# Attention phase: the two heads of a pair interleaved per column block, with score and transpose banks doubled

A Trainium2 kernel in raw Bass, reviewed for correctness before it was run.

## The reference

~~~python
import jax
import jax.numpy as jnp
from jax import lax
import numpy as np
D_MODEL = 1024
BATCH = 1
SEQ = 512
DEPTH = 2
GRID_W = 64
CTX_LEN = 256
N_MIXERS = 2
N_CONV_LAYERS = (DEPTH + 1) // 2
N_NA_LAYERS = DEPTH // 2
CONV_WIDTH = 31
NA_HEADS = 16
NA_HEAD_DIM = D_MODEL // NA_HEADS
NA_KH = 8
NA_KW = 16
NA_KB_W = 2 * NA_KW
NA_NCB = GRID_W // NA_KW
D_FF = ((8 * D_MODEL // 3 + 127) // 128) * 128
FFN_CONV_WIDTH = 3
N_MOD = 6
RMS_EPS = 1e-6
LN_EPS = 1e-5
NEG_INF = -1e30
kernel_name = 'hybrid_conv_natten_dit_block'
def rms_norm(x, g):
    xf = x.astype(jnp.float32)
    y = xf * lax.rsqrt(jnp.mean(xf * xf, axis=-1, keepdims=True) + RMS_EPS)
    return (y * g.astype(jnp.float32)).astype(x.dtype)
def layer_norm(x, g, b):
    xf = x.astype(jnp.float32)
    xc = xf - jnp.mean(xf, axis=-1, keepdims=True)
    y = xc * lax.rsqrt(jnp.mean(xc * xc, axis=-1, keepdims=True) + LN_EPS)
    return (y * g.astype(jnp.float32) + b.astype(jnp.float32)).astype(x.dtype)
def depthwise_conv(x, w):
    width = w.shape[0]
    pad = width // 2
    return lax.conv_general_dilated(
        x, w[:, None, :].astype(x.dtype), window_strides=(1,),
        padding=[(pad, width - 1 - pad)], dimension_numbers=('NWC', 'WIO', 'NWC'),
        feature_group_count=x.shape[-1])
def ada_mod(cond, w, b):
    m = jax.nn.silu(cond) @ w + b
    return jnp.split(m[..., None, :], N_MOD, axis=-1)
def modulate(h, shift, scale):
    return h * (1 + scale) + shift
def conformer_conv(h, w_pw1, b_pw1, w_dw, b_dw, ln_g, ln_b, w_pw2, b_pw2):
    u = h @ w_pw1 + b_pw1
    a, g = jnp.split(u, 2, axis=-1)
    u = a * jax.nn.sigmoid(g)
    u = depthwise_conv(u, w_dw) + b_dw
    u = jax.nn.silu(layer_norm(u, ln_g, ln_b))
    return u @ w_pw2 + b_pw2
def conv_ffn(h, w_up, w_dw, b_dw, w_down):
    u = h @ w_up
    gate, val = jnp.split(u, 2, axis=-1)
    gate = depthwise_conv(gate, w_dw) + b_dw
    return (jax.nn.gelu(gate) * val) @ w_down
def na_column_tables():
    qcol = np.arange(GRID_W).reshape(NA_NCB, NA_KW)
    kstart = np.clip(np.arange(NA_NCB) * NA_KW - NA_KW // 2, 0, GRID_W - NA_KB_W)
    kcol = kstart[:, None] + np.arange(NA_KB_W)[None, :]
    c0 = np.clip(qcol - NA_KW // 2, 0, GRID_W - NA_KW)
    kc = kcol[:, None, :]
    in_win = (kc >= c0[:, :, None]) & (kc < c0[:, :, None] + NA_KW)
    rel_idx = np.clip(kc - qcol[:, :, None] + NA_KW - 1, 0, 2 * NA_KW - 2)
    return kcol, in_win, rel_idx
def na_mixer(a_lat, a_ctx, w_qkv, w_o, rpb, with_ctx_queries):
    b, n, d = a_lat.shape
    rows = n // GRID_W
    kh = min(NA_KH, rows)
    scale = NA_HEAD_DIM ** -0.5
    qkv = (a_lat @ w_qkv).reshape(b, rows, GRID_W, 3, NA_HEADS, NA_HEAD_DIM)
    q_grid, k_grid, v_grid = qkv[..., 0, :, :], qkv[..., 1, :, :], qkv[..., 2, :, :]
    kv_c = (a_ctx @ w_qkv[:, d:]).reshape(b, a_ctx.shape[1], 2, NA_HEADS, NA_HEAD_DIM)
    k_c, v_c = kv_c[..., 0, :, :], kv_c[..., 1, :, :]
    kcol, in_win, rel_idx = na_column_tables()
    rpb_cols = jnp.where(jnp.asarray(in_win)[None, None],
                         rpb.astype(jnp.float32)[:, :, rel_idx], NEG_INF)
    n_loc = kh * NA_KB_W
    def attend_row(r):
        r0 = jnp.clip(r - kh // 2, 0, rows - kh)
        k_slab = lax.dynamic_slice_in_dim(k_grid, r0, kh, axis=1)[:, :, kcol]
        v_slab = lax.dynamic_slice_in_dim(v_grid, r0, kh, axis=1)[:, :, kcol]
        q_row = lax.dynamic_index_in_dim(q_grid, r, axis=1, keepdims=False).reshape(
            b, NA_NCB, NA_KW, NA_HEADS, NA_HEAD_DIM)
        row_rel = r0 + jnp.arange(kh) - r + (NA_KH - 1)
        bias = jnp.transpose(jnp.take(rpb_cols, row_rel, axis=1), (0, 2, 3, 1, 4))
        s_loc = jnp.einsum('bnqhd,bknjhd->bhnqkj', q_row, k_slab,
                           preferred_element_type=jnp.float32) * scale + bias
        s_ctx = jnp.einsum('bnqhd,bchd->bhnqc', q_row, k_c,
                           preferred_element_type=jnp.float32) * scale
        s = jnp.concatenate([s_loc.reshape(b, NA_HEADS, NA_NCB, NA_KW, n_loc), s_ctx], axis=-1)
        p = jax.nn.softmax(s, axis=-1).astype(v_grid.dtype)
        p_loc = p[..., :n_loc].reshape(b, NA_HEADS, NA_NCB, NA_KW, kh, NA_KB_W)
        o = (jnp.einsum('bhnqkj,bknjhd->bnqhd', p_loc, v_slab)
             + jnp.einsum('bhnqc,bchd->bnqhd', p[..., n_loc:], v_c))
        return o.reshape(b, GRID_W, d)
    o_lat = lax.map(attend_row, jnp.arange(rows))
    y_lat = jnp.moveaxis(o_lat, 0, 1).reshape(b, n, d) @ w_o
    y_ctx = None
    if with_ctx_queries:
        q_c = (a_ctx @ w_qkv[:, :d]).reshape(b, a_ctx.shape[1], NA_HEADS, NA_HEAD_DIM)
        s = jnp.einsum('bqhd,bkhd->bhqk', q_c, k_c, preferred_element_type=jnp.float32) * scale
        p = jax.nn.softmax(s, axis=-1).astype(v_c.dtype)
        y_ctx = jnp.einsum('bhqk,bkhd->bqhd', p, v_c).reshape(b, a_ctx.shape[1], d) @ w_o
    return y_lat, y_ctx
def setup_inputs(seed: int = 0) -> dict:
    key = jax.random.key(seed)
    ks = iter(jax.random.split(key, 32))
    D, F = D_MODEL, D_FF
    def nrm(shape, s):
        return jax.random.normal(next(ks), shape, jnp.float32) * s
    def gain(shape):
        return 1.0 + nrm(shape, 0.05)
    return {
        'x': nrm((BATCH, SEQ, D), 1.0),
        'c': nrm((BATCH, D), 1.0),
        'ctx': nrm((BATCH, CTX_LEN, D), 1.0),
        'c_ctx': nrm((D,), 1.0),
        'mod_w': nrm((DEPTH, D, N_MOD * D), 0.5 * D ** -0.5),
        'mod_b': nrm((DEPTH, N_MOD * D), 0.02),
        'mix_pre_g': gain((DEPTH, D)),
        'mix_post_g': gain((DEPTH, D)),
        'ffn_pre_g': gain((DEPTH, D)),
        'ffn_post_g': gain((DEPTH, D)),
        'cv_w_pw1': nrm((N_CONV_LAYERS, D, 2 * D), D ** -0.5),
        'cv_b_pw1': nrm((N_CONV_LAYERS, 2 * D), 0.02),
        'cv_w_dw': nrm((N_CONV_LAYERS, CONV_WIDTH, D), CONV_WIDTH ** -0.5),
        'cv_b_dw': nrm((N_CONV_LAYERS, D), 0.02),
        'cv_ln_g': gain((N_CONV_LAYERS, D)),
        'cv_ln_b': nrm((N_CONV_LAYERS, D), 0.02),
        'cv_w_pw2': nrm((N_CONV_LAYERS, D, D), D ** -0.5),
        'cv_b_pw2': nrm((N_CONV_LAYERS, D), 0.02),
        'na_w_qkv': nrm((N_NA_LAYERS, D, 3 * D), D ** -0.5),
        'na_w_o': nrm((N_NA_LAYERS, D, D), D ** -0.5),
        'na_rpb': nrm((N_NA_LAYERS, NA_HEADS, 2 * NA_KH - 1, 2 * NA_KW - 1), 0.5),
        'ffn_w_up': nrm((DEPTH, D, 2 * F), D ** -0.5),
        'ffn_w_dw': nrm((DEPTH, FFN_CONV_WIDTH, F), FFN_CONV_WIDTH ** -0.5),
        'ffn_b_dw': nrm((DEPTH, F), 0.02),
        'ffn_w_down': nrm((DEPTH, F, D), F ** -0.5),
    }
def reference(x, c, ctx, c_ctx, mod_w, mod_b, mix_pre_g, mix_post_g, ffn_pre_g, ffn_post_g,
              cv_w_pw1, cv_b_pw1, cv_w_dw, cv_b_dw, cv_ln_g, cv_ln_b, cv_w_pw2, cv_b_pw2,
              na_w_qkv, na_w_o, na_rpb, ffn_w_up, ffn_w_dw, ffn_b_dw, ffn_w_down):
    h_ctx = ctx
    for i in range(DEPTH):
        last = i == DEPTH - 1
        j = i // N_MIXERS
        use_na = (i % N_MIXERS) == 1
        sh1, sc1, g1, sh2, sc2, g2 = ada_mod(c, mod_w[i], mod_b[i])
        csh1, csc1, cg1, csh2, csc2, cg2 = ada_mod(c_ctx, mod_w[i], mod_b[i])
        a_lat = modulate(rms_norm(x, mix_pre_g[i]), sh1, sc1)
        need_ctx = use_na or not last
        a_ctx = modulate(rms_norm(h_ctx, mix_pre_g[i]), csh1, csc1) if need_ctx else None
        if use_na:
            y_lat, y_ctx = na_mixer(a_lat, a_ctx, na_w_qkv[j], na_w_o[j], na_rpb[j], not last)
        else:
            cv = (cv_w_pw1[j], cv_b_pw1[j], cv_w_dw[j], cv_b_dw[j],
                  cv_ln_g[j], cv_ln_b[j], cv_w_pw2[j], cv_b_pw2[j])
            y_lat = conformer_conv(a_lat, *cv)
            y_ctx = None if last else conformer_conv(a_ctx, *cv)
        x = x + g1 * rms_norm(y_lat, mix_post_g[i])
        ffn = (ffn_w_up[i], ffn_w_dw[i], ffn_b_dw[i], ffn_w_down[i])
        f_lat = conv_ffn(modulate(rms_norm(x, ffn_pre_g[i]), sh2, sc2), *ffn)
        x = x + g2 * rms_norm(f_lat, ffn_post_g[i])
        if not last:
            h_ctx = h_ctx + cg1 * rms_norm(y_ctx, mix_post_g[i])
            f_ctx = conv_ffn(modulate(rms_norm(h_ctx, ffn_pre_g[i]), csh2, csc2), *ffn)
            h_ctx = h_ctx + cg2 * rms_norm(f_ctx, ffn_post_g[i])
    return x
_drawn_inputs = setup_inputs
def setup_inputs(seed=0):
    import zlib
    import numpy as np
    out = dict(_drawn_inputs(seed))
    spreads = {}
    factors = {'mix_pre_g': 2.71,
     'mix_post_g': 2.726,
     'ffn_post_g': 2.815,
     'cv_b_pw1': 8.0,
     'cv_b_dw': 3.941,
     'cv_ln_g': 2.868,
     'cv_ln_b': 7.479,
     'cv_b_pw2': 4.441,
     'ffn_b_dw': 7.896}
    for name, (base, spread) in spreads.items():
        noise = np.random.default_rng([zlib.crc32(name.encode()), seed]).standard_normal(out[name].shape)
        drawn = base * np.exp(spread * noise) if base else spread * noise
        out[name] = jnp.asarray(drawn.astype(out[name].dtype))
    for name, factor in factors.items():
        out[name] = (out[name] * factor).astype(out[name].dtype)
    return out
~~~

## The kernel before

This version passed the check below.

Parts that the change does not touch are left out, as marked.

~~~python
from contextlib import ExitStack
import concourse.bass as bass
from concourse import mybir
F32 = mybir.dt.float32
F32R = mybir.dt.float32r
ALU = mybir.AluOpType
ACT = mybir.ActivationFunctionType
ds = bass.ds
P = 128
RING = 4
NEG_INF = -1e30
RMS_EPS = 1e-6
LN_EPS = 1e-5
GRID_W, NA_KH, NA_KW = 64, 8, 16
KB_W = 2 * NA_KW
LAT, CTX = "lat", "ctx"
def col_starts():
    return [min(max(n * NA_KW - NA_KW // 2, 0), GRID_W - KB_W) for n in range(GRID_W // NA_KW)]
class Phase:
    def __init__(self, name, kind, side, iters, kts, src, ring=RING, lo="pool", acc_evacs=0, width=P):
        self.name, self.kind, self.side, self.iters, self.kts, self.src = name, kind, side, iters, kts, src
        self.ring, self.lo, self.acc_evacs = ring, lo, acc_evacs
# ... lines 23 to 46 left out
def build(nc, x, ctx, mod_w, cv_w_pw1, cv_w_pw2, na_w_qkv, na_w_o, ffn_w_up, ffn_w_down, na_rpb,
          vectors, ident_in, mask_in, out):
    L, D = x.shape
    C = ctx.shape[0]
    N = {LAT: L, CTX: C}
    KD = D // P
    F = ffn_w_down.shape[1]
    KF = F // P
    MOD = 6 * KD
    TAPS = vectors["cv_w_dw"].shape[0] // KD
    PADC = TAPS // 2
    HEAD_D = 64
    NB = GRID_W // NA_KW
    SCALE = HEAD_D ** -0.5
    RPB_ROWS, RPB_COLS = na_rpb.shape[2], na_rpb.shape[3]
    RPB_HEAD = RPB_ROWS * RPB_COLS
    HEADS = na_rpb.shape[1]
    RUN = (NA_KH - 1) * RPB_COLS + NA_KW + KB_W
    STARTS = col_starts()
    WIN = NA_KH * KB_W
    OFFS = [STARTS[n] - NA_KW * n for n in range(NB)]
# ... lines 68 to 71 left out
    VT = (rows + P - 1) // P
    def w_cols(w, r0, kt, c, width=P):
        return w[r0:r0 + kt * P, ds(c, width)].rearrange("(k p) n -> p k n", p=P)
    CHUNK = 4 * P
    DOWN_K = [8, 7, 7]
    DOWN_R = [0, 8, 15]
# ... lines 78 to 115 left out
    INIT_EVACS = VT + 2 * KD
# ... lines 117 to 120 left out
    with stack:
        def sb(name, cols, dt=F32, on=stack):
            return on.enter_context(nc.sbuf_tensor(name, [P, cols], dt))
        def sem(name):
            return stack.enter_context(nc.semaphore(name))
        X = {LAT: sb("x_lat", KD * L), CTX: sb("x_ctx", KD * C)}
# ... lines 127 to 131 left out
        drv = sb("derived", 2 * 2 * 4 * KD)
        ident = sb("ident", P)
        ones = sb("ones", P)
        cond = sb("cond", 2 * KD)
        acc = {LAT: sb("feature_sum_lat", L), CTX: sb("feature_sum_ctx", C)}
        rowmax = [sb(f"row_max{i}", 1) for i in range(2)]
        negmax = [sb(f"neg_max{i}", 1) for i in range(2)]
        rowsum = [sb(f"row_sum{i}", 1) for i in range(2)]
        spacer, negmax_credit = sb("spacer", 1), sb("credit", 1)
        rowinv = [sb(f"row_inv{i}", 1) for i in range(2)]
        with ExitStack() as g:
            gate_in = [sb(f"gate_in{i}", L + 2, on=g) for i in range(1)]
            gate = [sb(f"gate{i}", L, on=g) for i in range(1)]
        with ExitStack() as g:
            sq = [sb(f"sq{i}", L, on=g) for i in range(2)]
        with ExitStack() as g:
            probs1 = sb("probs1", 512, on=g)
        ada_row = [sb(f"ada_row{i}", P) for i in range(2)]
        keep = sb("scratch_room", 2 * L + 8)
        Hhi, Hlo, Yh, SQ = {}, {}, {}, {}
        for side in (LAT, CTX):
            with ExitStack() as g:
                Hhi[side] = sb(f"h_hi_{side}", KD * N[side], F32R, on=g)
                Hlo[side] = sb(f"h_lo_{side}", KD * N[side], F32R, on=g)
            with ExitStack() as g:
                Yh[side] = sb(f"y_{side}", KD * N[side], on=g)
                SQ[side] = sb(f"squares_{side}", KD * N[side], on=g)
            sb(f"h_room_{side}", 2 * KD * N[side])
        with ExitStack() as g:
            tok = sb("x_by_token", (L + C) // P * D, on=g)
            vec_rows = sb("vector_rows", VT * P, on=g)
            rpb_rows = sb("rpb_rows", RPB_HEAD, on=g)
            rpb_back = sb("rpb_backwards", RPB_HEAD, on=g)
        UW = {s: N[s] + 2 * PADC for s in N}
# ... lines 166 to 181 left out
        with ExitStack() as g:
            Ghi[LAT] = sb("g_hi", KF * L, F32R, on=g)
            Glo[LAT] = sb("g_lo", KF * L, F32R, on=g)
        with ExitStack() as g:
            Ohi = sb("o_hi", KD * L, F32R, on=g)
            Olo = sb("o_lo", KD * L, F32R, on=g)
            qT = [sb(f"q{i}", L, on=g) for i in range(2)]
            kT = [sb(f"k{i}", L + C, on=g) for i in range(2)]
            vT = [sb(f"v{i}", NB * NA_KH * KB_W + C, on=g) for i in range(2)]
            vtok = [sb(f"v_by_token{i}", (2 * NB + 2) * P, on=g) for i in range(2)]
            bias = [sb(f"bias{i}", NB * 512, on=g) for i in range(2)]
            table = [sb(f"bias_table{i}", 2 * RUN, on=g) for i in range(1)]
            mask = sb("mask", NB * KB_W, on=g)
            scores = [sb(f"scores{i}", 512, on=g) for i in range(2)]
            probs = [sb("probs0", 512, on=g)]
            probsT = [sb(f"probs_t{i}", 512, on=g) for i in range(1)]
        probs.append(probs1)
        with ExitStack() as g:
            final = sb("final_by_token", L // P * D, on=g)
        sb("large_room", 2 * KF * L + 160)
        bank = [stack.enter_context(nc.psum_tensor(f"bank{i}", [P, 512], F32)) for i in range(8)]
        STAT, RINV = bank[4], bank[6]
        ADA_T = [bank[5], bank[7]]
        table_dram = nc.dram_tensor("padded_rpb", (NA_KW + na_rpb.shape[1] * RPB_HEAD + NA_KW,), F32,
                                    kind="Internal").ap()
        w_in = [sem(f"w_in{i}") for i in range(RING)]
        w_hi = sem("w_hi")
        w_lo = sem("w_lo")
        blk = sem("blk")
        evac = sem("evac")
        x_in, c_in, v_in, cst_in = sem("x_in"), sem("c_in"), sem("v_in"), sem("cst_in")
        rpb_in, pad_in, tab_in, mask_in_s = sem("rpb_in"), sem("pad_in"), sem("tab_in"), sem("mask_in")
        rpb_rev, rpb_out = sem("rpb_rev"), sem("rpb_out")
        zeros_s = sem("zeros")
        turned = sem("turned")
        ones_s = sem("ones_s")
        cond_s = sem("cond_s")
        row_out = sem("row_out")
# ... lines 220 to 255 left out
        def vcol(name, i):
            return vec[:, ds(at[name] + i, 1)]
        def window(ap, n, r0, r1):
            return ap.rearrange("p (r c) -> p r c", c=GRID_W)[:, r0:r1, STARTS[n]:STARTS[n] + KB_W]
        def mod_cols(side, layer, part):
            c0 = ((0 if side == LAT else 1) * 2 + layer) * MOD + part * KD
            return c0
        def drv_col0(side, layer, kind):
            return ((layer * 2 + (0 if side == LAT else 1)) * 4 + kind) * KD
        class Chain:
            def __init__(self, side, Y=None, gain=None, pre=None):
                self.side, self.Y, self.gain, self.pre, self.n = side, Y, gain, pre, N[side]
        def pre_of(side, layer, ffn):
# ... lines 269 to 297 left out
        up_pairs0 = {name: i * KF for i, name in enumerate(ups)}
        def loop(eng, ph, body, cuts=(), hooks=None, inside=None):
            hooks, inside = hooks or {}, inside or {}
            edges = sorted({0, *cuts, ph.iters - 1, ph.iters})
# ... lines 302 to 315 left out
        FFN_CUTS = (1, 5, 9)
        block = stack.enter_context(nc.Block())
        @block.sync
        def _(sp):
# ... lines 320 to 332 left out
            def tables(it, j, first):
                if not (first and j == 0):
                    sp.wait_ge(bias_rdy, it * 4 + 2 * j)
                for hp in range(2):
                    src = bass.AP(tensor=table_dram.tensor, offset=it * (4 * RPB_HEAD) + (2 * j + hp) * RPB_HEAD,
                                  ap=[[RPB_COLS, P // NA_KW], [1, NA_KW], [1, RUN]])
                    sp.dma_start(table[0][:, hp * RUN:(hp + 1) * RUN], src).then_inc(tab_in, 16)
            for ph in order:
                if ph.kind == "qkv":
# ... lines 342 to 363 left out
        def _(pool):
# ... lines 365 to 451 left out
            ph = phases["qkv"]
            def head_bias(m, hp):
                if hp == 0:
                    pool.wait_ge(tab_in, m * 32 + 32)
                for n in range(NB):
                    run = table[0][:, hp * RUN:(hp + 1) * RUN]
                    rel = bass.AP(tensor=run.tensor, offset=run.offset + RUN - 1 - NA_KW - OFFS[n],
                                  ap=[list(run.ap[0]), [-RPB_COLS, NA_KH], [-1, KB_W]])
                    mk = mask[:, n * KB_W:(n + 1) * KB_W]
                    mk = bass.AP(tensor=mk.tensor, offset=mk.offset, ap=[list(mk.ap[0]), [0, NA_KH], [1, KB_W]])
                    ins = pool.tensor_tensor(
                        bias[hp][:, n * 512:n * 512 + 256].rearrange("p (k j) -> p k j", j=KB_W),
                        rel, mk, ALU.add)
                ins.then_inc(bias_rdy, 1)
            pool.wait_ge(blk, ph.blk0)
            for hp in range(2):
                pool.memset(bias[hp][:, :], 0.0).then_inc(bias_z, 1)
            pool.wait_ge(bias_z, 2)
            pool.wait_ge(mask_in_s, 16)
            lo_first(ph, phases["down0l"])
            head_bias(0, 0)
            head_bias(0, 1)
            def qkv_body(it, last):
                for j in range(ph.per):
                    lo_ahead(ph, it, j, last)
                    mj = j // 3
                    if j % 3 == 2 and not (isinstance(it, int) and it == 0 and mj == 0):
                        for hp in range(2):
                            pool.wait_ge(s_max, it * 16 + (8 * mj - 8 + 4 * (hp + 1) + 2))
                            head_bias(it * 2 + mj, hp)
            loop(pool, ph, qkv_body, cuts=(1,))
            y_phase("o", "qkv", chains["ffn_l"].stat0 + 1)
            up_phase("up1", "o")
            y_phase("down1", "up1", chains["att_l"].stat0 + 1)
        @block.scalar
        def _(act):
            act.dma_start(ident[:, :], ident_in).then_inc(cst_in, 16)
            loads = 0
            for name, ap in vectors.items():
                r, n = at[name], ap.shape[0]
                done = 0
                while done < n:
                    p = (r + done) % P
                    k = min(n - done, P - p)
# ... lines 496 to 512 left out
            def hi_of(ph, it, j, first):
# ... lines 514 to 518 left out
                else:
                    act.wait_ge(blk, it * ph.per + (ph.blk0 + j - ph.ring + 1))
                act.activation(whi[s][:, 0:kt * P], raw[s][:, 0:kt * P], ACT.Copy).then_inc(w_hi, 1)
            def hi_ahead(ph, it, j, last):
                nj, nit, nph = j + ph.ring, it, ph
# ... lines 524 to 547 left out
            def hi_h(ch, t, j):
                act.wait_ge(t_rdy, t * 2 + (ch.h0 + j + 1))
                tile = ds(t * (2 * ch.n) + j * ch.n, ch.n)
                act.activation(Hhi[ch.side][:, tile], SQ[ch.side][:, tile],
                               ACT.Identity, bias=mod[:, ds(t * 2 + (ch.pre[1] + j), 1)]).then_inc(h_hi, 1)
            evs = 0
            for t in range(VT):
                act.wait_ge(turned, evs + 1)
                act.activation(vec[:, t * P:(t + 1) * P], bank[evs % 4][:, 0:P], ACT.Copy).then_inc(evac, 1)
                evs += 1
            act.wait_ge(evac, VT)
            act.activation(cond[:, :], vec[:, at["c"]:at["c"] + 2 * KD], ACT.Silu).then_inc(cond_s, 1)
            for side in (CTX, LAT):
                for k in range(KD):
                    act.wait_ge(turned, evs + 1)
                    act.activation(X[side][:, k * N[side]:(k + 1) * N[side]], bank[evs % 4][:, 0:N[side]],
                                   ACT.Copy).then_inc(evac, 1)
                    evs += 1
            def input_squares():
# ... lines 567 to 569 left out
            def glu_phase(name, prev):
# ... lines 571 to 574 left out
                def body(it, last):
                    for j in range(4):
                        p = j // 2
                        act.wait_ge(blk, it * 4 + (ph.blk0 + j + 1))
                        if j % 2 == 0:
                            act.wait_ge(glu, it * 2 + (g0 + p - 1))
                            act.activation(glu_a[p][:, 0:n], bank[j][:, 0:n], ACT.Identity,
                                           bias=vcol("cv_b_pw1", it * 2 + p)).then_inc(evac, 1)
                        else:
                            act.activation(glu_s[p][:, 0:n], bank[j][:, 0:n], ACT.Sigmoid,
                                           bias=vcol("cv_b_pw1", it * 2 + (KD + p))).then_inc(evac, 1)
                        hi_ahead(ph, it, j, last)
                loop(act, ph, body)
            def ada_phase(name, layer, m0, cuts=(), hooks=None):
                ph = phases[name]
                c0 = (layer * MOD + m0) // 4
                act.wait_ge(row_z, 2)
                def body(it, last):
                    for u in range(2):
                        act.wait_ge(blk, it * 8 + (ph.blk0 + 4 * u + 4))
                        for g in range(4):
                            r = slice(32 * g, 32 * g + 2)
                            ins = act.activation(ada_row[u][r, :], bank[u][r, 0:P], ACT.Copy)
                        ins.then_inc(row_out, 1)
                        act.wait_ge(ada_tr, it * 2 + (c0 + u + 1))
                        for i in range(4):
                            m = layer * MOD + m0 + 4 * u + i
                            cols = mod[:, ds(it * 8 + m, 2, step=2 * MOD)]
                            ins = act.activation(cols, ADA_T[u][:, 32 * i:32 * i + 2], ACT.Identity,
                                                 bias=vcol("mod_b", it * 8 + m))
                        ins.then_inc(ada_ev, 1)
                loop(act, ph, body, cuts, hooks)
            def ln_square(ch, t, j):
# ... lines 608 to 611 left out
            def ln_silu(ch, t, j):
                act.wait_ge(t_rdy, t * 2 + (ch.h0 + j + 1))
                bcol = vcol("cv_ln_b", t * 2 + j)
                tile = ds(t * (2 * ch.n) + j * ch.n, ch.n)
                act.activation(Hhi[ch.side][:, tile], V[ch.side][:, tile], ACT.Silu, bias=bcol).then_inc(h_hi, 1)
                act.activation(V[ch.side][:, tile], V[ch.side][:, tile], ACT.Silu, bias=bcol).then_inc(h_val, 1)
            def pairs_of(f, ch, a=0):
                def step(it):
# ... lines 620 to 622 left out
            def in_fori(f, ch):
                with act.Fori(0, KD // 2) as t:
                    pairs_of(f, ch)(t)
            def y_phase(name, prev, steps=None):
                ph = phases[name]
                n, Y, q0 = N[ph.side], y_of[name], sum0[name]
# ... lines 629 to 646 left out
                loop(act, ph, body)
            def up_phase(name, prev, layer, cuts=(), hooks=None, inside=None):
                ph = phases[name]
                n, p0 = N[ph.side], up_pairs0[name]
                hi_first(ph, phases[prev])
                act.wait_ge(pads, 2 * (ups.index(name) + 1))
                def body(it, last):
                    for j in range(4):
                        p = j // 2
                        act.wait_ge(blk, it * 4 + (ph.blk0 + j + 1))
                        if j % 2 == 0:
                            act.wait_ge(gate_cv, it * 2 + (p0 + p + 1))
                            act.activation(gate_in[0][:, 1:n + 1], bank[j][:, 0:n], ACT.Copy).then_inc(gate_t0, 1)
                            act.wait_ge(g_rdy, it * 2 + (p0 + p + 1))
                            act.activation(gate[0][:, 0:n], bank[j][:, 0:n], ACT.Identity,
# ... lines 662 to 710 left out
            def qkv_evac(m, q, b):
                act.wait_ge(blk, b(1))
                act.activation(qT[q][:, :].rearrange("p (n r c) -> p r n c", n=NB, c=NA_KW),
                               bank[0][:, 0:L].rearrange("p (r n c) -> p r n c", n=NB, c=NA_KW),
                               ACT.Copy, scale=SCALE).then_inc(kv_ev, 1)
                yield 0
                act.wait_ge(blk, b(2))
                act.activation(kT[q][:, L:L + C], bank[2][:, 0:C], ACT.Copy).then_inc(kv_ev, 1)
                act.activation(kT[q][:, 0:L], bank[1][:, 0:L], ACT.Copy).then_inc(kv_ev, 1)
                yield 1
                act.wait_ge(blk, b(3))
                for n in range(NB):
                    act.activation(vT[q][:, n * WIN:(n + 1) * WIN].rearrange("p (r c) -> p r c", c=KB_W),
                                   window(bank[3][:, 0:L], n, 0, NA_KH), ACT.Copy)
                act.activation(vT[q][:, NB * WIN:NB * WIN + C], bank[2][:, C:2 * C], ACT.Copy).then_inc(kv_ev, 2)
                yield 2
            def take_pair(it, mj, last):
                def b(k):
                    return it * 6 + (ph.blk0 + 3 * mj + k)
                for j in qkv_evac(None, mj, b):
                    hi_ahead(ph, it, 3 * mj + j, last)
            def exp_tile(m, t):
                par = t % 2
                act.wait_ge(s_neg, m * 8 + (t + 1))
                act.activation(probs[par][:, :], scores[par][:, :], ACT.Exp, bias=negmax[par][:, :],
                               accum_out=rowsum[par][:, :]).then_inc(p_exp, 1)
            def pt_copy(m, t):
                act.wait_ge(pt_tr, m * 8 + (t + 2))
                act.wait_ge(pv, m * 8 + (t + 1))
                act.activation(probsT[0][:, :], bank[7][:, :], ACT.Copy).then_inc(pt_ev, 1)
            def by_rows(ap):
                return ap.rearrange("p (n r c) -> p r n c", n=NB, c=NA_KW)
            def o_tile(t, m):
                return t[:, ds(m * L, L)].rearrange("p (r n c) -> p r n c", n=NB, c=NA_KW)
            def attend(m, ahead):
                exp_tile(m, 0)
                exp_tile(m, 1)
                ahead()
                for t in range(8):
                    pt_copy(m, t)
                    if t + 2 < 8:
                        exp_tile(m, t + 2)
                act.wait_ge(pv, m * 8 + 9)
                act.activation(o_tile(Ohi, m), by_rows(bank[4][:, :]), ACT.Copy).then_inc(o_hi, 1)
            act.activation(negmax_credit[:, :], ident[:, 0:1], ACT.Copy).then_inc(pt_ev, 1)
            take_pair(0, 0, False)
            with act.Fori(0, ph.iters - 2) as it:
                attend(it * 2, lambda: take_pair(it, 1, False))
                attend(it * 2 + 1, lambda: take_pair(it + 1, 0, False))
            for it in (ph.iters - 2, ph.iters - 1):
                last = it == ph.iters - 1
                attend(it * 2, lambda: take_pair(it, 1, last))
                attend(it * 2 + 1, lambda: None if last else take_pair(it + 1, 0, True))
            y_phase("o", "qkv")
# ... lines 765 to 769 left out
            for i in range(8):
                h, j = i // 4, i % 4
                act.wait_ge(out_tr, i + 1)
                act.activation(final[:, j * D + h * 512:j * D + (h + 1) * 512], bank[i % 4][:, :],
                               ACT.Copy).then_inc(out_ev, 1)
        @block.vector
        def _(dve):
            def lo_of(ph, it, j):
                s, kt = ph.slot(j), ph.kts[j]
                dve.wait_ge(w_hi, it * ph.per + (ph.spl0 + j + 1))
                dve.tensor_tensor(wlo[s][:, 0:kt * P], raw[s][:, 0:kt * P],
                                  whi[s][:, 0:kt * P].bitcast(F32), ALU.subtract).then_inc(w_lo, 1)
            dve.memset(negmax[0][:, :], 0.0).then_inc(gate_cv, 1)
            dve.memset(negmax[1][:, :], 0.0).then_inc(g_rdy, 1)
            dve.memset(rowmax[0][:, :], 0.0).then_inc(prod, 1)
            dve.memset(rowmax[1][:, :], 0.0).then_inc(prod, 1)
            dve.memset(rowinv[0][:, :], 0.0).then_inc(s_max, 1)
            dve.memset(spacer[:, :], 0.0).then_inc(s_max, 1)
            dve.memset(rowinv[1][:, :], 0.0).then_inc(o_lo, 1)
            def gains(side, layer, kinds):
# ... lines 790 to 870 left out
            def convolve(side, a, b):
                n, w = N[side], UW[side]
                g0, t0 = (2, 0) if side == CTX else (2 + KD, KD * (TAPS - 1))
                with dve.Fori(a, b) as t:
                    dve.wait_ge(glu, t * 2 + (g0 + 2))
                    for s in range(TAPS):
                        for j in range(2):
# ... lines 878 to 882 left out
                            else:
                                dve.wait_ge(tap, t * (2 * (TAPS - 1)) + (t0 + 2 * s - 1 + j))
                                ins = dve.scalar_tensor_tensor(v, u, w_col, v, ALU.mult, ALU.add)
                            ins.then_inc(conv if s == TAPS - 1 else tap, 1)
            def ln_first(ch, i):
                dve.wait_ge(stat, ch.stat0 + 1)
# ... lines 889 to 911 left out
            dve.wait_ge(mods, 16)
            def up_phase(name, layer, summed_before, cuts=(), hooks=None, inside=None):
                ph = phases[name]
                side, n, p0 = ph.side, N[ph.side], up_pairs0[name]
# ... lines 916 to 942 left out
                     {1: lambda it: ln_centre_pair(ll, it - 1),
                      5: lambda it: (ln_scale_pair(ll, it - 5), ln_lo_pair(ll, it - 5))})
            post_now(ml)
            pre_now(ml)
            up_phase("up0l", 0, sum0["down0l"], FFN_CUTS,
                     {1: lambda: recip(fc, 1), 5: lambda: recip(fc, 2)},
                     {1: lambda it: update_pair(fc, it - 1), 5: lambda it: modulate_pair(fc, it - 5)})
            post_now(fl)
            pre_now(fl)
            def v_by_token(m, q):
                for b in range(3):
                    w = 512 if b < 2 else 256
                    dve.wait_ge(vt_tr, m * 3 + (b + 1))
                    dve.tensor_copy(vtok[q][:, b * 512:b * 512 + w], bank[7][:, 0:w]).then_inc(vt_ev, 1)
            def take_max(i, t):
                par, hp, n = t % 2, t // 4, t % 4
                if t % 4 == 0:
                    dve.wait_ge(bias_rdy, i[0] * 2 + (hp + 1))
                dve.wait_ge(s_rdy, i[0] * 8 + (t + 1))
                dve.memset(spacer[:, :], 0.0)
                dve.tensor_tensor_reduce(out=scores[par][:, :], in0=bank[5 + par][:, :],
                                         in1=bias[hp][:, n * 512:(n + 1) * 512], scale=1.0, scalar=-3e38,
                                         op0=ALU.add, op1=ALU.max,
                                         accum_out=rowmax[par][:, :]).then_inc(s_max, 1)
                dve.wait_ge(s_max, i[0] * 8 + (t + 3))
                dve.tensor_scalar(negmax[par][:, :], rowmax[par][:, :], -1.0, None, ALU.mult).then_inc(s_neg, 1)
            def normalise(i, t):
                par = t % 2
                dve.wait_ge(p_exp, i[0] * 8 + (t + 1))
                dve.reciprocal(rowinv[par][:, :], rowsum[par][:, :]).then_inc(p_inv, 1)
                dve.wait_ge(p_inv, i[0] * 8 + (t + 1))
                dve.tensor_scalar(probs[par][:, :], probs[par][:, :], rowinv[par][:, :], None,
                                  ALU.mult).then_inc(p_nrm, 1)
            def attend(m, q):
                v_by_token(m, q)
                i = (m,)
                take_max(i, 0)
                take_max(i, 1)
                normalise(i, 0)
                normalise(i, 1)
                for t in range(2, 8):
                    take_max(i, t)
                    normalise(i, t)
                dve.wait_ge(o_hi, m + 1)
                o = [t[:, ds(m * L, L)].rearrange("p (r n c) -> p r n c", n=NB, c=NA_KW) for t in (Olo, Ohi)]
                b4 = bank[4][:, :].rearrange("p (n r c) -> p r n c", n=NB, c=NA_KW)
                dve.tensor_tensor(o[0], b4, o[1].bitcast(F32), ALU.subtract).then_inc(o_lo, 1)
            with dve.Fori(0, KD // 2) as it:
                attend(it * 2, 0)
                attend(it * 2 + 1, 1)
            post_now(al)
            pre_now(al)
            up_phase("up1", 1, sum0["down1"])
            post_now(chains["out_l"])
        @block.tensor
        def _(pe):
            pe.wait_ge(cst_in, 16)
            n_loads = sum(-(-((at[name] % P) + ap.shape[0]) // P) for name, ap in vectors.items())
            pe.wait_ge(v_in, 16 * n_loads)
# ... lines 1002 to 1006 left out
            for t in range(VT):
                b = own_bank()
                r = min(P, rows - t * P)
                pe.transpose(b[:, 0:r], vec_rows[0:r, t * P:(t + 1) * P], ident[0:r, 0:r]).then_inc(turned, 1)
                evs += 1
            for side, s, t0 in ((CTX, c_in, L // P), (LAT, x_in, 0)):
                pe.wait_ge(s, 16)
                for k in range(KD):
                    b = own_bank()
                    for t in range(N[side] // P):
                        ins = pe.transpose(b[:, t * P:(t + 1) * P],
                                           tok[:, (t0 + t) * D + k * P:(t0 + t) * D + (k + 1) * P], ident[:, :])
                    ins.then_inc(turned, 1)
                    evs += 1
            def ada_phase(name, layer, m0, cuts=(), hooks=None):
                ph = phases[name]
                c0 = (layer * MOD + m0) // 4
                pe.wait_ge(evac, ph.evac0)
                def body(it, last):
                    for u in range(2):
                        for b in range(4):
# ... lines 1028 to 1030 left out
                            for i in range(2):
                                k = 2 * b + i
                                for g in range(4):
                                    c = i * CHUNK + g * P
                                    ins = pe.matmul(bank[u][32 * g:32 * g + 2, 0:P], cond[:, k:2 * KD:KD],
                                                    raw[s][:, c:c + P], start=(k == 0), stop=(k == KD - 1))
                            ins.then_inc(blk, 1)
                        pe.wait_ge(row_out, it * 2 + (c0 + u + 1))
                        pe.transpose(ADA_T[u][:, 0:P], ada_row[u][:, :], ident[:, :]).then_inc(ada_tr, 1)
                loop(pe, ph, body, cuts, hooks)
            def products(b, n, s, kts, hi, lo, k0, first, last, ready=None):
                for k in range(kts):
                    if ready:
# ... lines 1044 to 1050 left out
            def split_wait(ph, it, j):
                pe.wait_ge(w_lo, it * ph.per + (ph.spl0 + j + 1))
            def linear(name, ready, cuts=(), hooks=None):
                ph = phases[name]
                n = N[ph.side]
                hi, lo = (Ohi, Olo) if name == "o" else (Hhi[ph.side], Hlo[ph.side])
                def body(it, last):
                    for j in range(4):
# ... lines 1059 to 1068 left out
                        products(bank[j][:, 0:n], n, ph.slot(j), KD, hi, lo, 0, True, True,
                                 ready if at_first else None).then_inc(blk, 1)
                loop(pe, ph, body, (1, *cuts), hooks)
            def down(name, pairs0, steps=None):
                ph = phases[name]
                n = N[ph.side]
                pe.wait_ge(evac, ph.evac0)
                def body(it, last):
                    for j in range(ph.per):
# ... lines 1078 to 1081 left out
                        products(bank[t][:, 0:n], n, ph.slot(j), DOWN_K[part], Ghi[ph.side], Glo[ph.side],
                                 DOWN_R[part], part == 0, part == 2,
                                 (g_rdy, 1 + pairs0) if (it, t) == (0, 0) else None).then_inc(blk, 1)
                        for step in (steps or {}).get((it, j), ()):
                            step()
                loop(pe, ph, body)
            def stat_sum(ch, name):
                pe.wait_ge(summed, sum0[name] + KD + 1)
                pe.matmul(STAT[:, 0:ch.n], ones[:, :], acc[ch.side][:, :], start=True, stop=True).then_inc(stat, 1)
            def stat_squares(ch):
                for k in range(KD):
                    pe.wait_ge(x_sq, ch.sq0 + k + 1)
                    ins = pe.matmul(STAT[:, 0:ch.n], ones[:, :], SQ[ch.side][:, k * ch.n:(k + 1) * ch.n],
                                    start=(k == 0), stop=(k == KD - 1))
                ins.then_inc(stat, 1)
            pe.wait_ge(cond_s, 1)
            def normed(name):
# ... lines 1099 to 1127 left out
            pe.wait_ge(evac, ph.evac0)
            def qkv_products(it, mj, first=False):
                ready = normed("ffn_l") if first else None
                def ev(k):
                    if not first:
                        pe.wait_ge(kv_ev, it * 10 + (5 * mj - 5 + k))
                b0, n1, n2 = bank, L, C
                s = [ph.slot(3 * mj + j) for j in range(3)]
                split_wait(ph, it, 3 * mj)
                ev(1)
                products(b0[0][:, 0:n1], n1, s[0], KD, Hhi[LAT], Hlo[LAT], 0, True, True,
                         ready).then_inc(blk, 1)
                split_wait(ph, it, 3 * mj + 1)
                ev(5)
                products(b0[1][:, 0:n1], n1, s[1], KD, Hhi[LAT], Hlo[LAT], 0, True, True)
                products(b0[2][:, 0:n2], n2, s[1], KD, Hhi[CTX], Hlo[CTX], 0, True, True).then_inc(blk, 1)
                split_wait(ph, it, 3 * mj + 2)
                products(b0[3][:, 0:n1], n1, s[2], KD, Hhi[LAT], Hlo[LAT], 0, True, True)
                pe.wait_ge(kv_ev, it * 10 + (5 * mj + 2))
                products(b0[2][:, n2:2 * n2], n2, s[2], KD, Hhi[CTX], Hlo[CTX], 0, True, True).then_inc(blk, 1)
            def turn_v(m, q, b):
                if b == 0:
                    pe.wait_ge(kv_ev, m * 5 + 5)
                    pe.wait_ge(pt_ev, m * 8 + 1)
                else:
                    pe.wait_ge(vt_ev, m * 3 + b)
                for i in range(4 if b < 2 else 2):
                    ins = pe.transpose(bank[7][:, i * P:(i + 1) * P],
                                       vT[q][:, (4 * b + i) * P:(4 * b + i + 1) * P], ident[:, :])
                ins.then_inc(vt_tr, 1)
            def score(m, q, t):
                hp, n = t // 4, t % 4
                rows_ = slice(hp * HEAD_D, (hp + 1) * HEAD_D)
                lhs = qT[q][rows_, n * P:(n + 1) * P]
                b = bank[5 + t % 2]
                pe.wait_ge(s_max, m * 8 + (t + 1))
                pe.matmul(b[:, 0:256], lhs, window(kT[q][rows_, 0:L], n, 0, NA_KH), start=True, stop=True)
                pe.matmul(b[:, 256:512], lhs, kT[q][rows_, L:L + C], start=True, stop=True).then_inc(s_rdy, 1)
            def turn_p(m, t):
                pe.wait_ge(p_nrm, m * 8 + (t + 1))
                pe.wait_ge(pt_ev, m * 8 + (t + 1))
                for i in range(4):
                    ins = pe.transpose(bank[7][:, i * P:(i + 1) * P], probs[t % 2][:, i * P:(i + 1) * P], ident[:, :])
                ins.then_inc(pt_tr, 1)
            def weighted(m, q, t):
                hp, n = t // 4, t % 4
                if t == 0:
                    pe.wait_ge(o_lo, m + 1)
                pe.wait_ge(pt_ev, m * 8 + (t + 2))
                for i in range(4):
                    c = 2 * n + i if i < 2 else 2 * NB + i - 2
                    ins = pe.matmul(bank[4][hp * HEAD_D:(hp + 1) * HEAD_D, n * P:(n + 1) * P],
                                    vtok[q][:, c * P + hp * HEAD_D:c * P + (hp + 1) * HEAD_D],
                                    probsT[0][:, i * P:(i + 1) * P], start=(i == 0), stop=(i == 3))
                ins.then_inc(pv, 1)
            def attend(m, q, ahead):
                turn_v(m, q, 0)
                score(m, q, 0)
                turn_v(m, q, 1)
                score(m, q, 1)
                turn_v(m, q, 2)
                ahead()
                pe.wait_ge(vt_ev, m * 3 + 3)
                for t in range(8):
                    turn_p(m, t)
                    if t < 6:
                        score(m, q, t + 2)
                    weighted(m, q, t)
            qkv_products(0, 0, first=True)
            pe.transpose(bank[7][:, 0:P], ident[:, :], ident[:, :]).then_inc(pt_tr, 1)
            pe.matmul(bank[4][0:HEAD_D, 0:2], ident[:, 0:HEAD_D], ident[:, 0:2], start=True, stop=True).then_inc(pv, 1)
            with pe.Fori(0, ph.iters - 1) as it:
                attend(it * 2, 0, lambda: qkv_products(it, 1))
                attend(it * 2 + 1, 1, lambda: qkv_products(it + 1, 0))
            last = ph.iters - 1
            attend(2 * last, 0, lambda: qkv_products(last, 1))
            attend(2 * last + 1, 1, lambda: None)
            linear("o", (o_lo, 1))
            stat_sum(al, "o")
            stat_squares(al)
            linear("up1", normed("att_l"))
            down("down1", 2 * KF)
            fin = chains["out_l"]
            stat_sum(fin, "down1")
            for i in range(8):
                h, j = i // 4, i % 4
                pe.wait_ge(x_up, fin.up0 + 4 * (h + 1))
                pe.wait_ge(evac, phases["down1"].evac0 + KD)
                if i >= 4:
                    pe.wait_ge(out_ev, i - 3)
                for k in range(4):
                    kk = 4 * h + k
                    ins = pe.transpose(bank[i % 4][:, k * P:(k + 1) * P],
                                       X[LAT][:, kk * L + j * P:kk * L + (j + 1) * P], ident[:, :])
                ins.then_inc(out_tr, 1)
VECTORS = ["mod_b", "mix_pre_g", "mix_post_g", "ffn_pre_g", "ffn_post_g", "cv_b_pw1", "cv_b_dw", "cv_ln_g",
           "cv_ln_b", "cv_b_pw2", "cv_w_dw", "ffn_b_dw", "ffn_w_dw", "c", "c_ctx"]
MATRICES = ["mod_w", "cv_w_pw1", "cv_w_pw2", "na_w_qkv", "na_w_o", "ffn_w_up", "ffn_w_down", "na_rpb"]
def kernel(**inputs):
# ... lines 1227 to 1231 left out
    def give(name, a):
        arrays[f"in_{name}"] = a
        return nc.dram_tensor(f"in_{name}", a.shape, F32, kind="ExternalInput").ap()
# ... lines 1235 to 1250 left out
    out = nc.dram_tensor("out", tuple(x.shape), F32, kind="ExternalOutput").ap()
# ... lines 1252 to 1255 left out
~~~

## The change

The attention loop used to finish four column blocks of one head and then four of the other, with one transpose bank and one transposed-probability buffer. Now tile t is head t % 2 of block t // 2, so the two heads' score matmuls sit on different row halves of the array and their output matmuls on different column halves. Scores alternate between banks 5/6 and 0/1, and transposed probabilities alternate between banks 7 and 2, borrowing the projection banks once they have been evacuated. The vector engine now issues each new max one tile ahead of the normalisation that follows it.

~~~diff
--- before.py
+++ after.py
@@ -144,9 +144,9 @@
             gate = [sb(f"gate{i}", L, on=g) for i in range(1)]
         with ExitStack() as g:
             sq = [sb(f"sq{i}", L, on=g) for i in range(2)]
         with ExitStack() as g:
-            probs1 = sb("probs1", 512, on=g)
+            probs1, probsT1 = sb("probs1", 512, on=g), sb("probs_t1", 512, on=g)
         ada_row = [sb(f"ada_row{i}", P) for i in range(2)]
         keep = sb("scratch_room", 2 * L + 8)
         Hhi, Hlo, Yh, SQ = {}, {}, {}, {}
         for side in (LAT, CTX):
@@ -193,15 +193,18 @@
             table = [sb(f"bias_table{i}", 2 * RUN, on=g) for i in range(1)]
             mask = sb("mask", NB * KB_W, on=g)
             scores = [sb(f"scores{i}", 512, on=g) for i in range(2)]
             probs = [sb("probs0", 512, on=g)]
-            probsT = [sb(f"probs_t{i}", 512, on=g) for i in range(1)]
+            probsT = [sb("probs_t0", 512, on=g)]
         probs.append(probs1)
+        probsT.append(probsT1)
         with ExitStack() as g:
             final = sb("final_by_token", L // P * D, on=g)
         sb("large_room", 2 * KF * L + 160)
         bank = [stack.enter_context(nc.psum_tensor(f"bank{i}", [P, 512], F32)) for i in range(8)]
         STAT, RINV = bank[4], bank[6]
+        SCORES = [[bank[5], bank[6]], [bank[0], bank[1]]]
+        TURNED = [bank[7], bank[2]]
         ADA_T = [bank[5], bank[7]]
         table_dram = nc.dram_tensor("padded_rpb", (NA_KW + na_rpb.shape[1] * RPB_HEAD + NA_KW,), F32,
                                     kind="Internal").ap()
         w_in = [sem(f"w_in{i}") for i in range(RING)]
@@ -476,9 +479,9 @@
                     lo_ahead(ph, it, j, last)
                     mj = j // 3
                     if j % 3 == 2 and not (isinstance(it, int) and it == 0 and mj == 0):
                         for hp in range(2):
-                            pool.wait_ge(s_max, it * 16 + (8 * mj - 8 + 4 * (hp + 1) + 2))
+                            pool.wait_ge(s_max, it * 16 + (8 * mj - 8 + 7 + hp + 2))
                             head_bias(it * 2 + mj, hp)
             loop(pool, ph, qkv_body, cuts=(1,))
             y_phase("o", "qkv", chains["ffn_l"].stat0 + 1)
             up_phase("up1", "o")
@@ -729,16 +732,17 @@
                     return it * 6 + (ph.blk0 + 3 * mj + k)
                 for j in qkv_evac(None, mj, b):
                     hi_ahead(ph, it, 3 * mj + j, last)
             def exp_tile(m, t):
-                par = t % 2
+                h = t % 2
                 act.wait_ge(s_neg, m * 8 + (t + 1))
-                act.activation(probs[par][:, :], scores[par][:, :], ACT.Exp, bias=negmax[par][:, :],
-                               accum_out=rowsum[par][:, :]).then_inc(p_exp, 1)
+                act.activation(probs[h][:, :], scores[h][:, :], ACT.Exp, bias=negmax[h][:, :],
+                               accum_out=rowsum[h][:, :]).then_inc(p_exp, 1)
             def pt_copy(m, t):
                 act.wait_ge(pt_tr, m * 8 + (t + 2))
-                act.wait_ge(pv, m * 8 + (t + 1))
-                act.activation(probsT[0][:, :], bank[7][:, :], ACT.Copy).then_inc(pt_ev, 1)
+                if t >= 2:
+                    act.wait_ge(pv, m * 8 + t)
+                act.activation(probsT[t % 2][:, :], TURNED[t % 2][:, :], ACT.Copy).then_inc(pt_ev, 1)
             def by_rows(ap):
                 return ap.rearrange("p (n r c) -> p r n c", n=NB, c=NA_KW)
             def o_tile(t, m):
                 return t[:, ds(m * L, L)].rearrange("p (r n c) -> p r n c", n=NB, c=NA_KW)
@@ -954,14 +958,14 @@
                     w = 512 if b < 2 else 256
                     dve.wait_ge(vt_tr, m * 3 + (b + 1))
                     dve.tensor_copy(vtok[q][:, b * 512:b * 512 + w], bank[7][:, 0:w]).then_inc(vt_ev, 1)
             def take_max(i, t):
-                par, hp, n = t % 2, t // 4, t % 4
-                if t % 4 == 0:
+                par, hp, n = t % 2, t % 2, t // 2
+                if t < 2:
                     dve.wait_ge(bias_rdy, i[0] * 2 + (hp + 1))
                 dve.wait_ge(s_rdy, i[0] * 8 + (t + 1))
                 dve.memset(spacer[:, :], 0.0)
-                dve.tensor_tensor_reduce(out=scores[par][:, :], in0=bank[5 + par][:, :],
+                dve.tensor_tensor_reduce(out=scores[par][:, :], in0=SCORES[n % 2][hp][:, :],
                                          in1=bias[hp][:, n * 512:(n + 1) * 512], scale=1.0, scalar=-3e38,
                                          op0=ALU.add, op1=ALU.max,
                                          accum_out=rowmax[par][:, :]).then_inc(s_max, 1)
                 dve.wait_ge(s_max, i[0] * 8 + (t + 3))
@@ -977,13 +981,12 @@
                 v_by_token(m, q)
                 i = (m,)
                 take_max(i, 0)
                 take_max(i, 1)
-                normalise(i, 0)
-                normalise(i, 1)
-                for t in range(2, 8):
-                    take_max(i, t)
+                for t in range(8):
                     normalise(i, t)
+                    if t + 2 < 8:
+                        take_max(i, t + 2)
                 dve.wait_ge(o_hi, m + 1)
                 o = [t[:, ds(m * L, L)].rearrange("p (r n c) -> p r n c", n=NB, c=NA_KW) for t in (Olo, Ohi)]
                 b4 = bank[4][:, :].rearrange("p (n r c) -> p r n c", n=NB, c=NA_KW)
                 dve.tensor_tensor(o[0], b4, o[1].bitcast(F32), ALU.subtract).then_inc(o_lo, 1)
@@ -1154,55 +1157,69 @@
                 for i in range(4 if b < 2 else 2):
                     ins = pe.transpose(bank[7][:, i * P:(i + 1) * P],
                                        vT[q][:, (4 * b + i) * P:(4 * b + i + 1) * P], ident[:, :])
                 ins.then_inc(vt_tr, 1)
-            def score(m, q, t):
-                hp, n = t // 4, t % 4
-                rows_ = slice(hp * HEAD_D, (hp + 1) * HEAD_D)
-                lhs = qT[q][rows_, n * P:(n + 1) * P]
-                b = bank[5 + t % 2]
-                pe.wait_ge(s_max, m * 8 + (t + 1))
-                pe.matmul(b[:, 0:256], lhs, window(kT[q][rows_, 0:L], n, 0, NA_KH), start=True, stop=True)
-                pe.matmul(b[:, 256:512], lhs, kT[q][rows_, L:L + C], start=True, stop=True).then_inc(s_rdy, 1)
-            def turn_p(m, t):
+            def score(m, q, n, products_ahead=True):
+                if n < 2:
+                    pe.wait_ge(s_max, m * 8 + 2)
+                if n == 1 and products_ahead:
+                    pe.wait_ge(kv_ev, m * 5 + 8)
+                for part in range(2):
+                    for h in range(2):
+                        rows_ = slice(h * HEAD_D, (h + 1) * HEAD_D)
+                        keys = kT[q][rows_, L:L + C] if part else window(kT[q][rows_, 0:L], n, 0, NA_KH)
+                        if n >= 2 and part == 0:
+                            pe.wait_ge(s_max, m * 8 + (2 * n + h - 1))
+                        ins = pe.matmul(SCORES[n % 2][h][:, part * C:(part + 1) * C],
+                                        qT[q][rows_, n * P:(n + 1) * P], keys, start=True, stop=True)
+                        if part:
+                            ins.then_inc(s_rdy, 1)
+            def turn_p(m, t, products_ahead):
+                if t >= 2:
+                    pe.wait_ge(pt_ev, m * 8 + t)
+                elif t == 1 and products_ahead:
+                    pe.wait_ge(kv_ev, m * 5 + 10)
                 pe.wait_ge(p_nrm, m * 8 + (t + 1))
-                pe.wait_ge(pt_ev, m * 8 + (t + 1))
                 for i in range(4):
-                    ins = pe.transpose(bank[7][:, i * P:(i + 1) * P], probs[t % 2][:, i * P:(i + 1) * P], ident[:, :])
+                    ins = pe.transpose(TURNED[t % 2][:, i * P:(i + 1) * P], probs[t % 2][:, i * P:(i + 1) * P],
+                                       ident[:, :])
                 ins.then_inc(pt_tr, 1)
-            def weighted(m, q, t):
-                hp, n = t // 4, t % 4
-                if t == 0:
+            def weighted(m, q, n):
+                if n == 0:
                     pe.wait_ge(o_lo, m + 1)
-                pe.wait_ge(pt_ev, m * 8 + (t + 2))
+                pe.wait_ge(pt_ev, m * 8 + (2 * n + 3))
                 for i in range(4):
                     c = 2 * n + i if i < 2 else 2 * NB + i - 2
-                    ins = pe.matmul(bank[4][hp * HEAD_D:(hp + 1) * HEAD_D, n * P:(n + 1) * P],
-                                    vtok[q][:, c * P + hp * HEAD_D:c * P + (hp + 1) * HEAD_D],
-                                    probsT[0][:, i * P:(i + 1) * P], start=(i == 0), stop=(i == 3))
-                ins.then_inc(pv, 1)
-            def attend(m, q, ahead):
+                    for h in range(2):
+                        ins = pe.matmul(bank[4][h * HEAD_D:(h + 1) * HEAD_D, n * P:(n + 1) * P],
+                                        vtok[q][:, c * P + h * HEAD_D:c * P + (h + 1) * HEAD_D],
+                                        probsT[h][:, i * P:(i + 1) * P], start=(i == 0), stop=(i == 3))
+                        if i == 3:
+                            ins.then_inc(pv, 1)
+            def attend(m, q, ahead=None):
                 turn_v(m, q, 0)
                 score(m, q, 0)
                 turn_v(m, q, 1)
-                score(m, q, 1)
                 turn_v(m, q, 2)
-                ahead()
+                if ahead:
+                    ahead()
+                score(m, q, 1, bool(ahead))
                 pe.wait_ge(vt_ev, m * 3 + 3)
-                for t in range(8):
-                    turn_p(m, t)
-                    if t < 6:
-                        score(m, q, t + 2)
-                    weighted(m, q, t)
+                for n in range(NB):
+                    turn_p(m, 2 * n, bool(ahead))
+                    turn_p(m, 2 * n + 1, bool(ahead))
+                    if n + 2 < NB:
+                        score(m, q, n + 2)
+                    weighted(m, q, n)
             qkv_products(0, 0, first=True)
             pe.transpose(bank[7][:, 0:P], ident[:, :], ident[:, :]).then_inc(pt_tr, 1)
             pe.matmul(bank[4][0:HEAD_D, 0:2], ident[:, 0:HEAD_D], ident[:, 0:2], start=True, stop=True).then_inc(pv, 1)
             with pe.Fori(0, ph.iters - 1) as it:
                 attend(it * 2, 0, lambda: qkv_products(it, 1))
                 attend(it * 2 + 1, 1, lambda: qkv_products(it + 1, 0))
             last = ph.iters - 1
             attend(2 * last, 0, lambda: qkv_products(last, 1))
-            attend(2 * last + 1, 1, lambda: None)
+            attend(2 * last + 1, 1)
             linear("o", (o_lo, 1))
             stat_sum(al, "o")
             stat_squares(al)
             linear("up1", normed("att_l"))
~~~

## The check

The check is the build for the chip, then a run in the instruction-level simulator with its race detector on. The run must end, and the outputs must be finite and agree with the reference within bounds. The ways it can end:

A. it passes
B. a data race: two accesses to the same memory (SBUF, PSUM or DRAM) that nothing orders, a PSUM bank conflict among them
C. a semaphore race: a wait that different increments can meet, or an increment or clear that is not ordered with a wait and can change what the wait sees
D. deadlock or hang: instructions wait on each other for ever, whether the build finds the cycle, the simulator stops, or the run times out
E. NaN or inf turns up in an output or on the way
F. wrong values: finite, but they differ from the reference by more than the check allows
G. a read of memory that was never written or still holds another tile's data, or an access out of bounds
H. the build refuses the kernel: no space, an operand or instruction that the hardware rules do not allow, or a check of the builder such as low-precision accumulation
I. the chip stops the program with an error

## The review, before the run

Notation: m is the head pair (0 to 7), and t = 2n + h.

**Banks 0 and 1, shared by projections and odd-block scores.** This is the riskiest place.
- `kv_ev` rises by 5 per pair. For pair m+1, q gives 5m+6, context k 5m+7, latent k 5m+8 and v 5m+10.
- `score(m, q, 1)` waits for `m * 5 + 8`, so both banks have been evacuated.
- In the other direction, the next projections write bank 0 inside `ahead()`. `score(m, q, 0)` came earlier and waited for `s_max` ≥ 8m+2.
- Two credits plus 8m maxes make that value, so tile 7 of pair m-1 has been read.
- Block n ≥ 2 waits for `m * 8 + (2 * n + h - 1)`. `take_max(t')` ends at 8m+t'+3, and t' = 2(n-2)+h gives exactly that value.

**Bank 2, shared by context k/v and odd transposes.**
- `turn_p` at t = 1 waits for `kv_ev` ≥ 5m+10, after the v evacuation.
- Later transposes wait for `pt_ev` ≥ 8m+t, which is `pt_copy(t-2)` with the one credit counted.
- The next `ahead()` follows `turn_v`, which waits for 8m+1, the last copy of pair m-1.
- The last pair has no `ahead()`. Its `turn_v` wait on 5m+5 already covers banks 0 to 3.

**Handover to `linear("o", ...)`.** Its operand wait on `o_lo` does not itself protect bank 0. However, `turn_p(7, 7)` waited for `p_nrm`, which follows the last max. `weighted(7, 3)` waited for `pt_ev` ≥ 65, which is `pt_copy(7, 7)`.

**First write of bank 6.** It now comes before the first `vt_ev` wait. `turn_v(0)` still waits for pair 0's evacuations. Those follow projections gated by `normed("ffn_l")`, and hence the reads of RINV that produced H. The lines of `normed` are not shown.

**`probsT`.**
- `weighted` adds 2 to `pv`: 8m+2n+2 after head 0 and 8m+2n+3 after head 1.
- `pt_copy` at t ≥ 2 waits for 8m+t, exactly the same head of block n-1.
- For t < 2 no wait is needed, because the previous `attend` ended on `act.wait_ge(pv, m * 8 + 9)`.
- `weighted` waits for `pt_ev` ≥ 8m+2n+3, so both copies are present.

**Bank 4.** Two accumulation groups are open at once, on partitions 0–63 and 64–127. The Trainium skill's PSUM page says a start clears one bank only over the quadrants it writes, so the groups are independent. `ada_phase` already interleaves four such groups. In `score`, the two row halves always write different banks.

**Bias.** `bias[hp]` is last read at t = 6+hp, which gives `s_max` = 8(m-1)+9+hp. The new pool wait is the same number. `take_max` waits for `bias_rdy` ≥ 2m+hp+1 at t = 0 and 1, as produced.

**Vector order.** The order is max 0, max 1, norm 0, max 2, norm 1, and so on. `normalise(t)` waits for `p_exp`, so `scores`, `negmax` and `rowmax` are free for max t+2. `exp_tile(t+2)` comes after `pt_copy(t)`, so `probs` is free.

**Deadlock.**
- Of the scores, maxes 0 and 1 need only `score(0)`, which is issued before `ahead()`.
- The scalar engine therefore reaches `take_pair` and supplies `kv_ev`.
- Max 2 needs `score(1)`, and maxes 4 and 6 need scores 2 and 3. Each is issued before the `turn_p` that depends on it.
- `exp_tile(m, 1)` now depends on `bias(m, 1)`, which needs max (m-1, 7) and the table that head 0 already needed. Pool's `lo_ahead` there depends only on `take_pair(m)`. There is no cycle.

**Memory.** `probs1` plus `probsT1` take 1024 columns. The aliased span is 256 (`ada_row`) plus 1032. `probsT1` lies on `sq[1]` and most of `gate`, both finished before attention. The "o" phase can refill `sq` only from later matmuls. The pad column at 513 depends on that order too, and its code is not shown.

**Numerics.** The operands and per-tile arithmetic are unchanged. Block indices, bias slices and `vtok` columns match the new mapping.

Least trust: the reuse of banks 0 to 2 between projections and attention.

Chances: A 88%, B 4%, C 1%, D 3%, E 0.5%, F 2%, G 0.5%, H 1%, I 0%.

Forecast: A.

## The result

The version passed the check.

## Which parts matter

Each of these was run through the same check:

- the change without its part at lines 480 to 740 (from `pool.wait_ge(s_max, it * 16 + (8 * mj - 8 + 4 * (hp + 1) + 2))`) of the kernel before: failed with a data race ("RaceCondition: Single-core race (core 0) / READ(bias0) without proper synchronization with prior op WRITE(bias0) which is Pool instruction #286, but this READ is only synchronized with Pool instructions through #281. / Prior Instruction I-1334 :  PL TensorTensor out=[dt.float32@bias0_set+1024:[[2048, 128], [1, 256]]] in=[dt.float32@bias_table0_set+256:[[530, 128], [-31, 8], [-1, 32]], dt.float32@mask_set+64:[[128, 128], [0, 8], [1, 32]]] op=AluOpType.add ")

## Why

**Bias tables, which the run decides.** Under the new mapping `par, hp, n = t % 2, t % 2, t // 2`, head 0 reads `bias[0]` at tiles 0, 2, 4 and 6. Head 1 reads `bias[1]` at tiles 1, 3, 5 and 7. Two credits open `s_max`, so max t of pair m-1 brings it to 8(m-1)+t+3.

The new pool wait `8 * mj - 8 + 7 + hp + 2` asks for 8(m-1)+9 and 8(m-1)+10. These are exactly tiles 6 and 7, the last reader of each table. The old wait asked for 8(m-1)+6 on head 0, which is only tile 3.

The run without lines 480 to 740 failed on `bias0`. The write starts at element 1024, which is 2 * 512 and so block 2. The mask offset of 64 is 2 * 32 and agrees. The old `pt_copy` is restored in that run too, so attention cannot get past pair 0 (counted below). The late read is therefore tile 4 of pair 0, and the write belongs to the bias of pair 1. The old wait released Pool at `s_max` = 6, after tile 3.

**The waits on `pv` and `pt_ev`.** The left-out part also held `pt_copy`, and the reported race does not test it. By count, its old wait would also stall.
- `pv` opens at 1, and copy 1 of pair 0 would need 2.
- In tensor-engine order, `turn_p` 0 and 1 and `score(m, q, 2)` come first, and `weighted(m, q, 0)` after them.
- `weighted` waits for `pt_ev` ≥ 3, which is the credit plus copies 0 and 1.
- Copy 1 would wait for `weighted`, and `weighted` for copy 1.

The new text waits only from t = 2, for 8m+t, which is the same head of the block before. The second buffer `probsT1` makes that enough. This stall alone was not run.

**Banks 0 and 1.** Each pair adds 5 to `kv_ev`. With products ahead, `score(m, q, 1)` waits for `m * 5 + 8`: the q and both k evacuations of pair m+1. Before the next products, `score(m, q, 0)` waits for 8m+2, so tile 7 has been read. Within a pair, `2 * n + h - 1` waits for the same head two blocks back. By count this wait is not the only guard: each such score follows two `turn_p` calls, whose waits on `p_nrm` already come after the maxes that read those banks.

The order inside `attend` matters as well. `ahead()` stands before `score(m, q, 1, bool(ahead))`. If the score came first, the tensor engine would wait for evacuations of products that it issues only later (not run).

**Banks 2 and 7.** With products ahead, the first odd transpose waits for `m * 5 + 10`, after the v evacuation has read bank 2. Later transposes wait for `pt_ev` ≥ 8m+t, the copy two tiles back. For tile 0, bank 7 is protected by `pe.wait_ge(vt_ev, m * 3 + 3)`, after the last v block has been copied out.

**Bank 4.** Two accumulation groups are now interleaved in one bank, on partitions 0–63 and 64–127. The Trainium skill's PSUM page says a start clears status bits only in the 32-partition quadrants it writes. The groups share none. Two interleaved groups on the same partitions of one bank, each with its own start, would lose partial sums on a chip.

**Not settled.** Only the 480 to 740 part was removed, as one block. The bank, transpose and vector-order arguments rest on the code and on the pass of the whole.

## On a chip

Matmuls on different row halves may overlap on a chip, and the PSUM page of the Trainium skill says different row tiles must not write one bank at the same time; the code gives each head its own score bank. The two open groups in bank 4 rest on that page's measured per-quadrant clearing. No run on a chip is shown.

## The review in hindsight

The forecast was right. The step that the run confirms is the bias count: "`bias[hp]` is last read at t = 6+hp, which gives `s_max` = 8(m-1)+9+hp. The new pool wait is the same number." With the old number back, the race detector reported exactly that buffer.

The review put least trust in banks 0 to 2. Its counts there agree with the code, but no run with a part left out tests them, so that ranking is neither confirmed nor refuted. The `pt_copy` count, "8m+t, exactly the same head of block n-1", is likewise correct. The order it gave for deadlock, with `score(0)` before `ahead()` and the projections feeding `kv_ev`, matches the code. No real flaw stands out.

## What to carry to other kernels

When a change reorders which tile reads a buffer, recompute every wait of the engine that refills it, even on an engine whose own work did not change. Find the last reader under the new order, turn it into a semaphore value with the opening credits counted, and compare. Here the number for the old order released the refill after tile 3 while tiles 4 and 6 still had to read, and the race detector reported it.
